# A change to a kernel

A Trainium2 kernel in Tile. Each change is traced through the code before it is run; then its result is given, and at the end why.

## The inputs

From the reference program:

~~~python
D_MODEL = 1024
BATCH = 1
SEQ = 256
DEPTH = 2
PLE_DIM = 256
EPS = 1e-6
CHUNK = 64
ROPE_THETA = 10000.0
RET_HEADS = 4
RET_DK = 128
RET_DV = 256
RET_QK = RET_HEADS * RET_DK
RET_V = RET_HEADS * RET_DV
GDN_HEADS = 8
GDN_DK = 128
GDN_DV = 128
GDN_QK = GDN_HEADS * GDN_DK
GDN_V = GDN_HEADS * GDN_DV
GDN_CONV_DIM = 2 * GDN_QK + GDN_V
CONV_WIDTH = 4
D_FF = 2816
N_EXPERTS = 8
TOP_K = 2
D_FF_EXPERT = 1408
N_DENSE = (DEPTH + 1) // 2
N_MOE = DEPTH // 2
OFF_RQ = RET_QK
OFF_RK = OFF_RQ + RET_QK
OFF_RV = OFF_RK + RET_V
OFF_RG = OFF_RV + RET_V
OFF_GQKV = OFF_RG + GDN_CONV_DIM
OFF_GZ = OFF_GQKV + GDN_V
OFF_GA = OFF_GZ + GDN_HEADS
OFF_GB = OFF_GA + GDN_HEADS
OFF_MG_RET = OFF_GB + D_MODEL
D_IN = OFF_MG_RET + D_MODEL
SPLIT_IDX = (OFF_RQ, OFF_RK, OFF_RV, OFF_RG, OFF_GQKV, OFF_GZ, OFF_GA, OFF_GB, OFF_MG_RET)
D_FF_2 = 4 * D_MODEL
NEG_BIG = -1e30
M_HEADS = 4
M_DIM = D_MODEL // 16
M_WIDTH = M_HEADS * M_DIM
M_CONV = 4
M_CHUNK = 128
A_HEADS = 4
Q_BLOCK = 128
def setup_inputs(seed=0):
    out = dict(first_inputs(seed))
    for name, value in second_inputs(seed + 1).items():
        if name != "x":
            out[name + "_2"] = value
    return out
def setup_inputs(seed=0):
    import zlib
    import numpy as np
    out = dict(_drawn_inputs(seed))
    spreads = {}
    factors = {'norm_ple': 8.0,
     'mlstm_norm_g_2': 8.0,
     'diff_q_norm_g_2': 5.569,
     'diff_k_norm_g_2': 5.584,
     'diff_subln_g_2': 4.465,
     'hgrn_lb_param_2': 2.857,
     'hgrn_norm_g_2': 8.0,
     'norm2_g_2': 2.724}
    for name, (base, spread) in spreads.items():
        noise = np.random.default_rng([zlib.crc32(name.encode()), seed]).standard_normal(out[name].shape)
        drawn = base * np.exp(spread * noise) if base else spread * noise
        out[name] = __import__('jax').numpy.asarray(drawn.astype(out[name].dtype))
    for name, factor in factors.items():
        out[name] = (out[name] * factor).astype(out[name].dtype)
    return out
~~~

## The kernel

This version passes the check below. Parts that the changes do not touch are left out, as marked.

~~~python
import math
from contextlib import ExitStack
import numpy as np
import concourse.bass as bass
import concourse.tile as tile
from concourse import mybir
from concourse._compat import with_exitstack
F32 = mybir.dt.float32
F32R = mybir.dt.float32r
I32 = mybir.dt.int32
BF16 = mybir.dt.bfloat16
AF = mybir.ActivationFunctionType
OP = mybir.AluOpType
AX = mybir.AxisListType
PSUM = bass.MemoryType.PSUM
DRAM = bass.MemoryType.DRAM
D = 1024
T = 256
EPS = 1e-6
def _cols(lo, hi, w=256):
    return [(0, 8, c, w) for c in range(lo, hi, w)]
def _plan():
# ... lines 23 to 39 left out
PLAN = _plan()
def _pack(w, pieces):
    out = []
    for k0, nk, c0, n in pieces:
        b = w[k0 * 128:(k0 + nk) * 128, c0:c0 + n].reshape(nk, 128, n).transpose(1, 0, 2)
        out.append(np.ascontiguousarray(b).reshape(-1))
    return np.concatenate(out)
def _offsets(pieces):
    off, o = {}, 0
    for k0, nk, c0, n in pieces:
        off[k0, c0] = (o, nk, n)
        o += nk * n * 128
    return off
def _consts():
# ... lines 54 to 83 left out
    c["slots"] = np.tile(np.arange(128), (128, 1))
    c["first"] = np.tile(8 - np.arange(8), (128, 1))
# ... lines 86 to 91 left out
CONSTS = _consts()
GROUPS = {
# ... lines 94 to 99 left out
FIRST = ("V0 gt c0 c1 c2 c3 q0 u R0 R1 r0 k0 V1 r1 q1 v0 L q2 q3 v1 v2 m0 "
# ... lines 101 to 103 left out
SECOND = ("hqf aq mvo ak av s s s a s s s a a s a mqk m a m m m hig m s m s a hout m",
          "hqf mvo ak s aq s s av a s s a a s s a a mqk m m m s hig s m m m a hout m")
ROWS = ([f"{n}.{l}" for l in range(2) for n in ("norm_mix", "ret_gn", "norm_ffn", "norm_ple")] + ["norm_final"]
        + [f"{n}.{l}" for l in range(2) for n in ("norm1_g_2", "norm2_g_2")])
class Split:
    def __init__(self, hi, lo):
        self.hi, self.lo = hi, lo
class Tiles:
    def __init__(self, t):
        self.t = t
# ... lines 114 to 126 left out
class Kernel:
    def __init__(self, ctx, tc, A, out):
        self.ctx, self.tc, self.nc, self.A, self.out = ctx, tc, tc.nc, A, out
        p = lambda name, **k: ctx.enter_context(tc.tile_pool(name=name, **k))
# ... lines 131 to 133 left out
        self.wp.tile([128, 16], F32, name="shift", bufs=1)
# ... lines 135 to 137 left out
        self.nm = p("nm", bufs=2)
# ... lines 139 to 147 left out
        self.h = [self.hp.tile([128, D], F32, name=f"h{t}") for t in range(2)]
# ... lines 149 to 154 left out
        self.one1 = self.cst.tile([128, 1], F32, name="one1")
        nc.vector.memset(self.one1, 1.0)
        self.ones = self.cst.tile([128, 128], F32, name="ones")
        nc.vector.memset(self.ones, 1.0)
        self.idb, self.negb, self.nidb = (self.cst.tile([128, 128], BF16, name=n) for n in ("idb", "negb", "nidb"))
# ... lines 160 to 162 left out
    def consts(self, group, pool, queue=None):
        names = GROUPS[group]
        ct = pool.tile([128, sum(CONSTS[k].shape[1] for k in names)], F32, name="c_" + group, bufs=1)
        (queue or self.nc.gpsimd).dma_start(ct, self.A["c_" + group])
        o = 0
        for k in names:
            w = CONSTS[k].shape[1]
            self.c[k] = ct[:, o:o + w]
            o += w
    def piece(self, w, k0, c0, pool=None):
        name = w.split(".")[0]
        if name not in self.off:
            self.off[name] = _offsets(PLAN[name])
        o, nk, n = self.off[name][k0, c0]
        src = self.A[w]
        m = nk * n
        nc = self.nc
        raw = self.ahead.pop((w, k0, c0), None)
        if raw is None:
            if pool is not None:
                raw = pool.tile([128, m], F32, name=f"ahead{c0}")
            elif self.raw is None or self.turn == 0:
                raw = self.wp.tile([128, 2080], F32, name="wraw", bufs=2)
            else:
                raw = self.raw.tile([128, 2048], F32, name="xraw")
            self.turn ^= 1
            nc.sync.dma_start(raw[:, :m], bass.AP(tensor=src.tensor, offset=src.offset + o, ap=[[m, 128], [1, m]]))
        if pool is not None:
            self.ahead[w, k0, c0] = raw
            return
        hs, ls = [], []
        half = max(nk // 2, 1)
        for i in range(nk // half):
            hi = self.wp.tile([128, 1088], F32R, name="whi", bufs=4)
            lo = self.wp.tile([128, 1088], F32R, name="wlo", bufs=4)
            s = slice(i * half * n, (i + 1) * half * n)
            mm = half * n
            nc.scalar.activation(hi[:, :mm], raw[:, s], AF.Copy)
            nc.vector.tensor_tensor(lo[:, :mm], raw[:, s], hi[:, :mm], OP.subtract)
            h3 = hi[:, :mm].rearrange("p (k n) -> p k n", k=half)
            l3 = lo[:, :mm].rearrange("p (k n) -> p k n", k=half)
            for j in range(half):
                hs.append(h3[:, j, :])
                ls.append(l3[:, j, :])
        return hs, ls
    def bank(self, tag="acc", bufs=None):
        return self.ps.tile([128, 512], F32, name=tag, tag=tag, bufs=bufs or 4)
    def gemm_tok(self, x, wt, o, tok, k0=0, start=True, stop=True, passes=(0, 1, 2)):
        nc = self.nc
        hs, ls = wt
        n = len(hs)
        ts = slice(tok * 128, (tok + 1) * 128)
        for j in range(n):
            for i in passes:
                a, b = ((x.hi, hs), (x.lo, hs), (x.hi, ls))[i]
                nc.tensor.matmul(o, a[:, k0 + j, ts], b[j], start=start and i == 0 and j == 0,
                                 stop=stop and i == 2 and j == n - 1)
    def gemm_b(self, x, w, c0, cb, width=256, n=2, tt=False):
        ps = [self.bank("acc") for _ in range(2)]
# ... lines 222 to 236 left out
    def gemm_a(self, x, wt, ps, first=False):
        hs, ls = wt
        N = len(hs)
# ... lines 240 to 249 left out
    def new_split(self):
        hi = self.up.tile([128, 8 * T + 64], F32R, name="uhi")
        lo = self.up.tile([128, 8 * T + 64], F32R, name="ulo")
        return Split(Tiles(hi), Tiles(lo))
    def tsplit(self, src, x, t, nk=8, k0=0, scale=None):
        nc = self.nc
        for b in range(0, nk, 4):
            m = min(4, nk - b)
            ps = self.bank("sm")
            for j in range(m):
                nc.tensor.transpose(ps[:, j * 128:(j + 1) * 128], src[:, (b + j) * 128:(b + j + 1) * 128], self.ident)
            p3 = ps[:, :m * 128].rearrange("p (k n) -> p k n", k=m)
            if k0 + b == 4 and m == 4 and isinstance(x.hi, Tiles):
                p3 = ps[:, :512].rearrange("p (a k n) -> p a k n", a=2, k=2)
            ks, ts = slice(k0 + b, k0 + b + m), slice(t * 128, (t + 1) * 128)
            if scale is None:
                nc.scalar.activation(x.hi[:, ks, ts], p3, AF.Copy)
                nc.vector.tensor_tensor(x.lo[:, ks, ts], p3, x.hi[:, ks, ts], OP.subtract)
            else:
                nc.scalar.activation(x.hi[:, ks, ts], p3, AF.Copy, scale=scale)
                for d in range(2) if len(p3.shape) == 4 else (slice(None),):
                    i = (slice(None), d)
                    nc.vector.scalar_tensor_tensor(x.lo[:, ks, ts][i], p3[i], scale, x.hi[:, ks, ts][i], op0=OP.mult,
                                                   op1=OP.subtract)
    def t4(self):
        return self.nm.tile([128, D], F32, name="t4")
    def load_row(self, name, queue):
        src = self.A[name]
        self.rows[name] = self.nm.tile([128, D], F32, name="row")
        queue.dma_start(self.rows[name], bass.AP(tensor=src.tensor, offset=src.offset, ap=[[0, 128], [1, D]]))
    def row(self, name, queue=None):
        for n in ROWS[ROWS.index(name):][:2]:
            if n not in self.rows:
                self.load_row(n, queue or self.nc.gpsimd)
        return self.rows[name]
    def rsqrt(self, x, n, scale=1.0, eps=EPS, name="rq"):
        nc = self.nc
        tl = lambda i: self.sm.tile([128, n], F32, name=f"{name}{i}_{n}", bufs=4 if n == 1 else 2)
# ... lines 288 to 301 left out
    def mean_sq(self, x, sq=None):
        nc = self.nc
        if sq is None:
            sq = self.t4()
        ss = [self.sm.tile([128, 1], F32, name=f"ss{i}") for i in range(2)]
        for i in range(2):
            cs = slice(i * 512, (i + 1) * 512)
            nc.scalar.activation(sq[:, cs], x[:, cs], AF.Square, scale=1.0 / 32.0, accum_out=ss[i])
        nc.vector.tensor_tensor(ss[0], ss[0], ss[1], OP.add)
        return ss[0]
    def rms(self, t, g, out=None):
        nc = self.nc
        rs = self.rsqrt(self.mean_sq(self.h[t]), 1)
        xn = self.t4() if out is None else out
        for i in range(2):
            cs = slice(i * 512, (i + 1) * 512)
            nc.vector.scalar_tensor_tensor(xn[:, cs], self.h[t][:, cs], rs, g[:, cs], op0=OP.mult, op1=OP.mult)
        return xn
    def norm_t(self, g):
        u = self.new_split()
        for t in range(2):
            self.tsplit(self.rms(t, g), u, t)
        return u
    def norm_later(self, g, rs, xs=None, sq=(None, None), mid=None):
        nc = self.nc
        u = self.new_split()
        for t in range(2):
            x = self.t4()
            if xs is not None:
                xs.append(x)
            for i in range(2):
                cs = slice(i * 512, (i + 1) * 512)
                nc.vector.tensor_tensor(x[:, cs], self.h[t][:, cs], g[:, cs], OP.mult)
                self.tsplit(x[:, cs], u, t, nk=4, k0=4 * i)
            if mid and t == 0:
                mid()
        for t in range(2):
            rs.append(self.rsqrt(self.mean_sq(self.h[t], sq[t]), 1))
        return u
    def along_tokens(self, rs, dg=None, rsT=None):
        nc = self.nc
        if rsT is None:
            rsT = self.mp.tile([128, T], F32, name="rsT", bufs=1)
        if dg is None:
            dg = self.mp.tile([128, T], F32, name="dg", bufs=1)
# ... lines 347 to 353 left out
    def norm_twice(self, g0, g1, rs):
        nc = self.nc
        u = self.new_split()
        for t in range(2):
# ... lines 358 to 369 left out
            rs.append(self.sm.tile([128, 1], F32, name="r01", bufs=2))
            nc.vector.tensor_tensor(rs[t], r0, r1, OP.mult)
        return u
    def mixer(self, l):
        nc, tc = self.nc, self.tc
        with ExitStack() as cx:
            p = lambda name, **k: cx.enter_context(tc.tile_pool(name=name, **k))
            self.mp = p(f"mix{l}", bufs=2)
            self.n2 = 4
            self._mixer(l)
    def t2(self, name):
        return self.mp.tile([128, 512], F32, name=name, tag="t2", bufs=self.n2)
    def _mixer(self, l):
        nc, mp, c = self.nc, self.mp, self.c
        W = f"w_in.{l}"
        one = lambda shape, name, tag=None: mp.tile(shape, F32, name=name, tag=tag or name, bufs=1)
# ... lines 386 to 396 left out
        def loads(q):
            for i, n in enumerate(("a_log", "dt_bias")):
                s = self.A[f"{n}.{l}"]
                q.dma_start(gr[:, i * 8:(i + 1) * 8], bass.AP(tensor=s.tensor, offset=s.offset, ap=[[0, 128], [1, 8]]))
            q.dma_start(convw, self.A[f"conv_w.{l}"])
            s = self.A[f"gdn_gn.{l}"]
            q.dma_start(gdngn, bass.AP(tensor=s.tensor, offset=s.offset, ap=[[1, 128], [1, 1]]))
            self.consts("mixer", mp, q)
        def factors():
            for t in range(2):
                nc.vector.tensor_scalar(rh[t], rs[t], 0.5, None, op0=OP.mult)
                for n in ("cos", "sin"):
                    cs = c[n][:, t * 128:(t + 1) * 128]
                    nc.vector.tensor_scalar(cs, cs, rs[t], None, op0=OP.mult)
            st["rsT"] = self.along_tokens(rs, self.t2("dg"), self.t4()[:, 0:T])
# ... lines 412 to 416 left out
        def gates():
            def cb(t, ps):
                nc.vector.tensor_scalar(gx[:, t, :], ps[:, :8], rs[t], None, op0=OP.mult)
                nc.scalar.activation(beta[:, t * 8:(t + 1) * 8], ps[:, 8:16], AF.Tanh, scale=rh[t])
                nc.scalar.activation(m1[:, t, :242], ps[:, 16:258], AF.Tanh, scale=rh[t])
            self.gemm_b(u, W, 7168, cb, 258, 1)
            st["G"] = self.gates(gx, beta, gr, [g4(f"em{t}", f"e{t}") for t in range(2)])
        hT = {nm: [g4(f"{nm}{t}", f"{nm}{t}") for t in range(2)] for nm in "kqv"}
        qss = one([128, 16], "qss")
        def conv(nm, i):
            G = st["G"]
# ... lines 428 to 492 left out
        def ret_v(i):
            def cb(t, ps):
                nc.scalar.activation(rv[:, t, i * 512:(i + 1) * 512], ps, AF.Copy, scale=rs[t])
            self.gemm_b(u, W, 1024 + i * 512, cb, tt=i == 0 and l == 1)
        def ret(h):
            pS = self.bank("sm")
            nc.tensor.matmul(pS[:, 0:256], rT["k"][:, h, 0:128], rT["q"][:, h, :], start=True, stop=True)
            nc.tensor.matmul(pS[:, 256:384], rT["k"][:, h, 128:256], rT["q"][:, h, 128:256], start=True, stop=True)
            S = self.t2("S")
# ... lines 502 to 510 left out
            for t in range(2):
                bs = self.sm.tile([128, 6], F32, name="bst")
# ... lines 513 to 523 left out
        def ret_gate(i):
            if i == 0:
                st["yr"], st["rgn"] = self.new_split(), self.row(f"ret_gn.{l}")
            def cb(t, ps):
                cs = slice(i * 512, (i + 1) * 512)
                g = self.t2("g")
                nc.scalar.activation(g, ps, AF.Silu, scale=rs[t])
                nc.vector.tensor_tensor(g, g, st["rgn"][:, cs], OP.mult)
                nc.vector.tensor_tensor(ry[:, t, cs], ry[:, t, cs], g, OP.mult)
                self.tsplit(ry[:, t, cs], st["yr"], t, nk=4, k0=4 * i)
            self.gemm_b(u, W, 2048 + i * 512, cb)
        def merge(i):
            if "mg" not in st:
                st["mg"] = t8("mg", "xa")
            a, w = 242 + 258 * i, 258
            b = a + w
            def cb(t, ps):
                if a < 1024:
                    e = min(b, 1024)
                    nc.scalar.activation(m1[:, t, a:e], ps[:, :e - a], AF.Tanh, scale=rh[t])
                if b > 1024:
                    s = max(a, 1024)
                    nc.scalar.activation(st["mg"][:, t, s - 1024:b - 1024], ps[:, s - a:w], AF.Tanh, scale=rh[t])
            self.gemm_b(u, W, 7168 + 16 + a, cb, 258, 1)
        def br_ret(i):
            def cb(t, ps):
                cs = slice(i * 512, (i + 1) * 512)
                nc.vector.scalar_tensor_tensor(m1[:, t, cs], m1[:, t, cs], 1.0, ps, op0=OP.add, op1=OP.mult)
            self.gemm_b(st["yr"], f"w_br_ret.{l}", i * 512, cb)
        def gdn_gate(i):
            if i == 0:
                st["gz"] = t8("gz", "xb")
            def cb(t, ps):
                nc.scalar.activation(st["gz"][:, t, i * 512:(i + 1) * 512], ps, AF.Silu, scale=rs[t])
            self.gemm_b(u, W, 6144 + i * 512, cb)
        def gdn(step):
            if "go" not in st:
                st["go"] = self.gdn_out(st["G"], hT, g4)
            return next(st["go"], None)
        def gated(t):
            if t == 0:
                st["yg"] = self.new_split()
            o = st["G"]["o"][t]
            nc.vector.tensor_tensor(o, o, st["gz"][:, t, :], OP.mult)
            self.tsplit(o, st["yg"], t, scale=gdngn)
        steps = dict(gt=gates, u=lambda: self.gdn_u(st["G"], hT["k"], g4), L=lambda: self.gdn_lanes(st["G"]),
                     k0=lambda: self.gdn_k0(st["G"], hT["k"], g4), lv=lambda: self.gdn_levels(st["G"]))
        for name, f in dict(k=lambda i: conv("k", i), q=lambda i: conv("q", i), v=lambda i: conv("v", i),
                            R=lambda i: rope("qk"[i]), V=ret_v, r=ret, g=ret_gate, m=merge, b=br_ret, z=gdn_gate,
# ... lines 573 to 575 left out
        for i, step in enumerate(FIRST[l].split()):
            steps[step]()
            if i == 0 and l == 0:
                loads(nc.sync)
                self.row("norm_mix.0", nc.sync)
            if i == 0 and l == 1:
                factors()
        xm = self.new_split()
# ... lines 584 to 586 left out
            def cb(t, ps, i=i):
                cs = slice(i * 512, (i + 1) * 512)
                nc.vector.scalar_tensor_tensor(m[t][:, cs], mg[:, t, cs], 1.0, ps, op0=OP.add, op1=OP.mult)
                nc.vector.tensor_tensor(m[t][:, cs], m[t][:, cs], m1[:, t, cs], OP.add)
                self.tsplit(m[t][:, cs], xm, t, nk=4, k0=4 * i, scale=0.5)
            self.gemm_b(st["yg"], f"w_br_gdn.{l}", i * 512, cb)
        for i in range(2):
            def cb(t, ps, i=i):
                cs = slice(i * 512, (i + 1) * 512)
                nc.vector.tensor_tensor(self.h[t][:, cs], self.h[t][:, cs], ps, OP.add)
            self.gemm_b(xm, f"w_out.{l}", i * 512, cb, tt=i == 1)
    def gemm_down(self, x, w, k, acc, start, stop, k0=0):
        self.down_tok(x, self.piece(w, k, 0), acc, (0, 1), start, stop, k0)
    def down_tok(self, x, wt, acc, ts, start, stop, k0=0):
        hs, ls = wt
        width = 512 if isinstance(x.hi, Tiles) else 256
        for t in ts:
            for n in range(0, 1024, width):
                a, b = n % 512, n % 512 + width
                self.gemm_tok(x, ([q[:, n:n + width] for q in hs], [q[:, n:n + width] for q in ls]),
                              acc[t][n // 512][:, a:b], t, k0=k0, start=start and not a, stop=stop and b == 512)
    def last_downs(self, w, parts, acc, scale=None):
        wts = [self.piece(w, k, 0) for _, k, _ in parts]
        for t in range(2):
            for i, (x, _, k0) in enumerate(parts):
                self.down_tok(x, wts[i], acc, (t,), False, i == 1, k0)
            for n in range(2):
                ns = slice(n * 512, (n + 1) * 512)
                h = self.h[t][:, ns]
                if scale is None:
                    self.nc.vector.tensor_tensor(h, h, acc[t][n], OP.add)
                else:
                    self.nc.vector.scalar_tensor_tensor(h, acc[t][n], scale[t], h, op0=OP.mult, op1=OP.add)
    def ple_table(self, l, pt=None):
        nc = self.nc
        if pt is None:
            pt = self.pp.tile([128, 2, T], F32, name="pT", bufs=1)
        nc.gpsimd.dma_start(pt, self.A[f"p.{l}"])
        hi = self.pp.tile([128, 2, T], F32R, name="pThi", bufs=1)
        lo = self.pp.tile([128, 2, T], F32R, name="pTlo", bufs=1)
# ... lines 627 to 629 left out
        ple = self.pp.tile([128, 2, D], F32, name="ple", bufs=1)
        hs, ls = self.piece(f"w_ple.{l}", 0, 0)
        def part(t, n):
            ns = slice(n * 512, (n + 1) * 512)
            ps = self.bank("sm")
            self.gemm_tok(x, ([a[:, ns] for a in hs], [a[:, ns] for a in ls]), ps, t)
            nc.scalar.activation(ple[:, t, ns], ps, AF.Copy)
        return ple, [lambda t=t, n=n: part(t, n) for t in range(2) for n in range(2)]
    def ple(self, l, ple):
# ... lines 639 to 641 left out
        half = self.sm.tile([128, 2], F32, name="half", bufs=1)
# ... lines 643 to 645 left out
            def cb(t, ps, i=i):
                cs = slice(i * 512, (i + 1) * 512)
                g = self.t2("pg")
                nc.scalar.activation(g, ps, AF.Tanh, scale=half[:, t:t + 1])
                nc.vector.scalar_tensor_tensor(g, g, 1.0, ple[:, t, cs], op0=OP.add, op1=OP.mult)
                nc.vector.scalar_tensor_tensor(self.h[t][:, cs], g, 0.5, self.h[t][:, cs], op0=OP.mult, op1=OP.add)
            self.gemm_b(u, f"w_ple_gate.{l}", i * 512, cb, tt=True)
    def ffn(self):
        nc = self.nc
        with self.tc.tile_pool(name="pl0", bufs=1) as self.pp, self.tc.tile_pool(name="ffn", bufs=2) as self.mp:
            rs = []
            ple, parts = self.ple_table(0)
            u = self.norm_later(self.row("norm_ffn.0"), rs, mid=lambda: (parts[0](), parts[1]()))
            for f in parts[2:]:
                f()
# ... lines 661 to 663 left out
            for i in range(11):
                ps = []
                for w in ("ffn_w_gate", "ffn_w_up"):
                    wt = self.piece(w, 0, i * 256)
                    ps.append(self.bank("sm"))
                    self.gemm_a(u, wt, ps[-1], i == 0 and len(ps) == 1)
                    if down:
                        down()
# ... lines 672 to 677 left out
                hi = self.mp.tile([128, 2, T], F32R, name="hhi", bufs=3)
                lo = self.mp.tile([128, 2, T], F32R, name="hlo", bufs=3)
# ... lines 680 to 689 left out
        yield
    def final_norm(self):
        with self.tc.tile_pool(name="fin", bufs=2) as self.mp:
            g = self.row("norm_final")
            for t in range(2):
                self.rms(t, g, self.h[t])
    def moe(self):
        nc = self.nc
        with self.tc.tile_pool(name="pl1", bufs=1) as self.pp:
            with self.tc.tile_pool(name="moe", bufs=2) as self.mp, self.tc.tile_pool(name="xraw", bufs=2) as self.raw:
                self._moe()
            self.raw = None
            yield
            with self.tc.tile_pool(name="plg", bufs=2) as self.mp:
                self.ple(1, self.ple1)
        yield
    def _moe(self):
        nc, mp, c = self.nc, self.mp, self.c
        one = lambda shape, name, dt=F32: mp.tile(shape, dt, name=name, bufs=1)
        self.consts("moe", mp)
        rt = one([128, 8, 8], "router")
        nc.gpsimd.dma_start(rt, self.A["router"])
        rhi, rlo = one([128, 8, 8], "rhi", F32R), one([128, 8, 8], "rlo", F32R)
        nc.vector.tensor_copy(rhi, rt)
        nc.vector.tensor_tensor(rlo, rt, rhi, OP.subtract)
        rs, xn = [], []
        uk = [(one([128, D], f"ukh{t}", F32R), one([128, D], f"ukl{t}", F32R)) for t in range(2)]
        self.ple1, parts = self.ple_table(
            1, mp.tile([128, 1408], F32, name="pT", tag="hh", bufs=1)[:, 0:2 * T].rearrange("p (k n) -> p k n", k=2))
        parts[0]()
        u = self.norm_later(self.row("norm_ffn.1"), rs, xn, [lo for _, lo in uk])
        for f in parts[1:3]:
            f()
        lg, lT = one([128, 2, 8], "lg"), mp.tile([128, 1408], F32, name="lT", tag="hh", bufs=1)[0:8, 0:T]
        pl, pt = self.bank("acc"), self.bank("sm")
        for t in range(2):
            ts = slice(t * 128, (t + 1) * 128)
            n = 0
            for a, b in ((u.hi, rhi), (u.hi, rlo), (u.lo, rhi)):
                for j in range(8):
                    nc.tensor.matmul(pl[0:8, ts], b[:, j, :], a[:, j, ts], start=n == 0, stop=n == 23)
                    n += 1
        nc.vector.tensor_copy(lT, pl[0:8, :T])
        for t in range(2):
            nc.tensor.transpose(pt[:, t * 8:(t + 1) * 8], lT[:, t * 128:(t + 1) * 128], self.ident[0:8, 0:8])
            nc.vector.tensor_scalar(lg[:, t, :], pt[:, t * 8:(t + 1) * 8], rs[t], None, op0=OP.mult)
        for t in range(2):
            hi, lo = uk[t]
            nc.scalar.activation(hi, xn[t], AF.Copy)
            nc.vector.tensor_tensor(lo, xn[t], hi, OP.subtract)
        first = c["first"][:, None, :].to_broadcast([128, 2, 8])
        mx, oh = [one([128, 2], f"mx{i}") for i in range(2)], [one([128, 2, 8], f"oh{i}") for i in range(2)]
        w, wm = one([128, 2, 8], "w"), one([128, 2], "wm")
        bc = lambda x: x[:, :, None].to_broadcast([128, 2, 8])
        for i in range(2):
            nc.vector.tensor_reduce(mx[i], lg, axis=AX.X, op=OP.max)
            nc.vector.tensor_tensor(w, lg, bc(mx[i]), OP.is_equal)
            nc.vector.tensor_tensor(w, w, first, OP.mult)
            nc.vector.tensor_reduce(wm, w, axis=AX.X, op=OP.max)
            nc.vector.tensor_tensor(oh[i], w, bc(wm), OP.is_equal)
            if i == 0:
                nc.vector.scalar_tensor_tensor(lg, oh[0], -3e38, lg, op0=OP.mult, op1=OP.add)
        sel = one([128, 2, 8], "sel")
        nc.vector.tensor_tensor(sel, oh[0], oh[1], OP.add)
        pp = self.bank("sm")
        nc.tensor.matmul(pp[:, 0:16], c["tri"], sel.rearrange("p t e -> p (t e)"), start=True, stop=True)
        nc.tensor.matmul(pp[:, 16:32], self.ones, sel.rearrange("p t e -> p (t e)"), start=True, stop=True)
        parts[3]()
        e, gw = one([128, 2], "e"), one([128, 2, 8], "gw")
        nc.vector.tensor_tensor(e, mx[1], mx[0], OP.subtract)
        nc.scalar.activation(e, e, AF.Exp)
        r = one([128, 2], "r")
        nc.vector.tensor_scalar(r, e, 1.0, None, op0=OP.add)
        nc.vector.reciprocal(r, r)
        nc.vector.tensor_tensor(e, e, r, OP.mult)
        nc.vector.tensor_tensor(gw, oh[0], bc(r), OP.mult)
        nc.vector.tensor_tensor(w, oh[1], bc(e), OP.mult)
        nc.vector.tensor_tensor(gw, gw, w, OP.add)
        rhl = one([128, 2, 2], "rhl", F32R)
        for t in range(2):
            nc.vector.tensor_copy(rhl[:, t, 0:1], rs[t])
            nc.vector.tensor_tensor(rhl[:, t, 1:2], rs[t], rhl[:, t, 0:1], OP.subtract)
        ghl = one([128, 2, 8, 2], "ghl", F32R)
        nc.vector.tensor_copy(ghl[:, :, :, 0], gw)
        nc.vector.tensor_tensor(ghl[:, :, :, 1], gw, ghl[:, :, :, 0], OP.subtract)
        pos, cnt = one([128, 2, 8], "pos"), one([128, 8], "cnt")
        tot = one([128, 2, 8], "tot")
        nc.vector.tensor_copy(tot, pp[:, 16:32].rearrange("p (t e) -> p t e", t=2))
        nc.vector.tensor_copy(pos, pp[:, 0:16].rearrange("p (t e) -> p t e", t=2))
        nc.vector.tensor_tensor(pos[:, 1, :], pos[:, 1, :], tot[:, 0, :], OP.add)
        nc.vector.tensor_tensor(cnt, tot[:, 0, :], tot[:, 1, :], OP.add)
        nc.vector.tensor_tensor(pos, pos, sel, OP.mult)
        self.experts(uk, pos, ghl, rhl, 0)
        most, mosti = one([128, 1], "most"), one([128, 1], "mosti", I32)
        nc.vector.tensor_reduce(most, cnt, axis=AX.X, op=OP.max)
        nc.vector.tensor_copy(mosti, most)
        self.piece("w_ple_gate.1", 0, 0, self.pp)
        n = nc.values_load(mosti[0:1, 0:1], min_val=0, max_val=256)
        with self.tc.If(n > 128):
            self.experts(uk, pos, ghl, rhl, 1)
    def experts(self, uk, pos, ghl, rhl, s):
        nc, mp, c = self.nc, self.mp, self.c
        ps1 = mp.tile([128, 16], F32, name="ps1", bufs=1)
        nc.vector.tensor_scalar(ps1, pos.rearrange("p t e -> p (t e)"), -1.0 - 128 * s, None, op0=OP.add)
        x = self.gather(uk, pos, ghl, rhl, ps1, 0)
        scatter = None
        for e0 in range(0, 8, 2):
            xe, gs, PT = x
            out = []
            for e in range(2):
                hh = mp.tile([128, 1408], F32, name="hh", tag="hh", bufs=1)
                for i in range(4):
                    if i == 2 and e == 0 and scatter:
                        scatter()
                    ps = []
                    for w in ("exp_w_gate", "exp_w_up"):
                        ps.append(self.bank("acc"))
                        for k in (0, 4):
                            wt = self.piece(f"{w}.{e0 + e}", k, i * 352)
                            self.gemm_tok(xe, wt, ps[-1][:, :352], e, k0=k, start=k == 0, stop=k == 4)
                    cs = slice(i * 352, (i + 1) * 352)
                    nc.scalar.activation(hh[:, cs], ps[0][:, :352], AF.Silu, scale=gs[e][:, 1:2])
                    nc.vector.scalar_tensor_tensor(hh[:, cs], ps[1][:, :352], gs[e][:, 1:2], hh[:, cs], op0=OP.mult, op1=OP.mult)
                hT = Split(mp.tile([128, 11, 128], F32R, name="hThi", bufs=1), mp.tile([128, 11, 128], F32R, name="hTlo", bufs=1))
                self.tsplit(hh, hT, 0, nk=11)
                if e == 0 and e0 < 6:
                    x = self.gather(uk, pos, ghl, rhl, ps1, e0 + 2)
                py = [self.bank("acc") for _ in range(2)]
                for k in range(0, 11, 2):
                    hs, ls = self.piece(f"exp_w_down.{e0 + e}", k, 0)
                    for n in range(2):
                        ns = slice(n * 512, (n + 1) * 512)
                        self.gemm_tok(hT, ([a[:, ns] for a in hs], [a[:, ns] for a in ls]), py[n], 0, k0=k, start=k == 0,
                                      stop=k == 10)
                y = Split(mp.tile([128, D], F32R, name="yhi"), mp.tile([128, D], F32R, name="ylo"))
                for n in range(2):
                    ns = slice(n * 512, (n + 1) * 512)
                    nc.scalar.activation(y.hi[:, ns], py[n], AF.Copy, scale=gs[e][:, 0:1])
                    nc.vector.scalar_tensor_tensor(y.lo[:, ns], py[n], gs[e][:, 0:1], y.hi[:, ns], op0=OP.mult,
                                                   op1=OP.subtract)
                out.append(y)
            def scatter(PT=PT, out=out):
                for t in range(2):
                    for n in range(2):
                        ns = slice(n * 512, (n + 1) * 512)
                        po = self.bank("sm")
                        i = 0
                        for e in range(2):
                            for y in (out[e].hi, out[e].lo):
                                nc.tensor.matmul(po, PT[:, e, t * 128:(t + 1) * 128], y[:, ns], start=i == 0, stop=i == 3)
                                i += 1
                        nc.vector.tensor_tensor(self.h[t][:, ns], self.h[t][:, ns], po, OP.add)
        scatter()
    def gather(self, uk, pos, ghl, rhl, ps1, e0):
        nc, mp, c = self.nc, self.mp, self.c
        P, PT = [], mp.tile([128, 2, T], F32R, name="PT")
        for t in range(2):
            p = mp.tile([128, 2, 128], F32R, name=f"P{t}", bufs=1)
            for e in range(2):
                nc.vector.tensor_scalar(p[:, e, :], c["slots"], ps1[:, t * 8 + e0 + e:t * 8 + e0 + e + 1], None,
                                        op0=OP.is_equal)
            P.append(p)
        pt = self.bank("sm")
        for e in range(2):
            for t in range(2):
                nc.tensor.transpose(pt[:, (e * 2 + t) * 128:(e * 2 + t + 1) * 128], P[t][:, e, :].bitcast(F32), self.ident)
        nc.scalar.activation(PT, pt.rearrange("p (e n) -> p e n", e=2), AF.Copy)
        xe = self.new_split()
        for i, dst in ((0, xe.hi), (1, xe.lo)):
            for k in range(0, 8, 2):
                pg = self.bank("sm")
                for j in range(2):
                    ks = slice((k + j) * 128, (k + j + 1) * 128)
                    for t in range(2):
                        nc.tensor.matmul(pg[:, j * 256:(j + 1) * 256], uk[t][i][:, ks], P[t], start=t == 0, stop=t == 1)
                nc.scalar.activation(dst[:, k:k + 2, :], pg.rearrange("p (k n) -> p k n", k=2), AF.Copy)
        gs = []
        for e in range(2):
            pg = self.bank("sm")
            for t in range(2):
                nc.tensor.matmul(pg[:, 0:2], P[t][:, e, :], ghl[:, t, e0 + e, :], start=t == 0, stop=t == 1)
            for t in range(2):
                nc.tensor.matmul(pg[:, 2:4], P[t][:, e, :], rhl[:, t, :], start=t == 0, stop=t == 1)
            g2 = self.sm.tile([128, 2], F32, name="gs")
            g3 = self.sm.tile([128, 2, 2], F32, name="g3")
            nc.vector.tensor_copy(g3, pg[:, 0:4].rearrange("p (a b) -> p a b", a=2))
            nc.vector.tensor_tensor(g2, g3[:, :, 0], g3[:, :, 1], OP.add)
            gs.append(g2)
        return xe, gs, PT
    def log1p_exp_neg_abs(self, x, shape):
        nc = self.nc
        n = shape[1]
        s = [self.sm.tile(shape, F32, name=f"sp{i}_{n}", bufs=1) for i in range(3)]
        z, u, e = s
        nc.vector.scalar_tensor_tensor(z, x, -1.0, x, op0=OP.mult, op1=OP.max)
        nc.scalar.activation(z, z, AF.Exp, scale=-1.0)
        nc.vector.tensor_scalar(u, z, 1.0, None, op0=OP.add)
        nc.vector.scalar_tensor_tensor(e, u, -1.0, z, op0=OP.add, op1=OP.subtract)
        nc.scalar.activation(z, u, AF.Ln)
        nc.vector.reciprocal(u, u)
        nc.vector.tensor_tensor(e, e, u, OP.mult)
        nc.vector.tensor_tensor(z, z, e, OP.subtract)
        return z
    def gates(self, gx, beta, gr, em):
        nc, mp = self.nc, self.mp
        self.tc.keep_in_program_order(nc.scalar.preload_act_table_set("natural_log_exp_and_others"))
        ga = mp.tile([128, 16], F32, name="ga", bufs=1)
        g3 = ga.rearrange("p (t h) -> p t h", t=2)
        nc.vector.tensor_tensor(g3, gx, gr[:, None, 8:16].to_broadcast([128, 2, 8]), OP.add)
        sp = self.log1p_exp_neg_abs(ga, [128, 16])
        nc.vector.scalar_tensor_tensor(sp, ga, 0.0, sp, op0=OP.max, op1=OP.add)
        ea = mp.tile([128, 8], F32, name="ea", bufs=1)
        nc.scalar.activation(ea, gr[:, 0:8], AF.Exp)
        s3 = sp.rearrange("p (t h) -> p t h", t=2)
        nc.vector.scalar_tensor_tensor(g3, s3, -1.0, ea[:, None, :].to_broadcast([128, 2, 8]), op0=OP.mult, op1=OP.mult)
        nc.vector.tensor_scalar(beta, beta, 0.5, 0.5, op0=OP.mult, op1=OP.add)
        pg = self.bank("sm")
        nc.tensor.matmul(pg[:, 0:16], self.c["tri"], ga, start=True, stop=True)
        nc.tensor.matmul(pg[:, 16:32], self.ones, ga, start=True, stop=True)
        gc = mp.tile([128, 32], F32, name="gc", bufs=1)
        nc.vector.tensor_copy(gc, pg[:, :32])
        dl = mp.tile([128, 16], F32, name="dl", bufs=1)
        nc.vector.tensor_tensor(dl, gc[:, 16:32], gc[:, 0:16], OP.subtract)
        nc.scalar.activation(dl, dl, AF.Exp)
        eg = mp.tile([128, 16], F32, name="eg", bufs=1)
        nc.scalar.activation(eg, gc[:, 0:16], AF.Exp)
        ngc = mp.tile([128, 16], F32, name="ngc", bufs=1)
        nc.vector.tensor_scalar(ngc, gc[:, 0:16], -1.0, None, op0=OP.mult)
        for t in range(2):
            for b in range(2):
                pr = self.bank("sm")
                for j in range(4):
                    h = b * 4 + j
                    js = slice(j * 128, (j + 1) * 128)
                    nc.tensor.matmul(pr[:, js], ga[:, t * 8 + h:t * 8 + h + 1].to_broadcast([128, 128]), self.c["tri"],
                                     start=True, stop=False)
                    nc.tensor.matmul(pr[:, js], self.negb, self.idb, start=False, stop=True)
                for j in range(4):
                    h = b * 4 + j
                    nc.scalar.activation(em[t][:, h * 128:(h + 1) * 128], pr[:, j * 128:(j + 1) * 128], AF.Exp,
                                         bias=ngc[:, t * 8 + h:t * 8 + h + 1])
        return dict(em=em, beta=beta, dl=dl, eg=eg)
    def gdn_u(self, G, kT, g4):
        nc, mp = self.nc, self.mp
        U = mp.tile([128, 16, 128], F32, name="U", bufs=1)
        G["U"] = U
        kk = mp.tile([128, 16], F32, name="kk", bufs=1)
# ... lines 937 to 953 left out
        col = lambda n: mp.tile([128, 16], F32, name=n, bufs=1)
# ... lines 955 to 967 left out
        scr = self.dr.tile([16, 4, 32, 32], F32, name="scrU", bufs=2)
# ... lines 969 to 971 left out
        L = self.t4()
# ... lines 973 to 975 left out
    def gdn_k0(self, G, kT, g4):
        nc = self.nc
        k0 = g4("k0tok", "ra")
        G["k0"] = k0
        for b in range(2):
            pt = self.bank("sm")
            for j in range(4):
                h = b * 4 + j
                nc.tensor.transpose(pt[:, j * 128:(j + 1) * 128], kT[0][:, h * 128:(h + 1) * 128], self.ident)
            nc.vector.tensor_tensor(k0[:, b * 512:(b + 1) * 512].rearrange("p (h d) -> p h d", h=4),
                                    pt.rearrange("p (h d) -> p h d", h=4),
                                    G["dl"][:, b * 4:(b + 1) * 4, None].to_broadcast([128, 4, 128]), OP.mult)
    def gdn_lanes(self, G):
        nc, mp = self.nc, self.mp
        U, L = G["U"], G["L"]
# ... lines 991 to 1000 left out
        scr = self.dr.tile([16, 4, 32, 2, 16], F32, name="scrX", bufs=2)
# ... lines 1002 to 1004 left out
    def gdn_levels(self, G):
        nc, mp = self.nc, self.mp
        U, scr = G["U"], G["scr"]
        XA = mp.tile([128, 16, 64], F32, name="XA", bufs=1)
        nc.vector.memset(XA[0:32, :, 32:64], 0.0)
        Xc = mp.tile([128, 16, 32], F32, name="Xc", bufs=1)
# ... lines 1011 to 1048 left out
    def gdn_out(self, G, hT, g4):
# ... lines 1050 to 1065 left out
        R = v[0]
        S = qs = None
        for t in range(2):
# ... lines 1069 to 1089 left out
            if t == 0:
                S = g4("S", "rb")
                for b in range(2):
# ... lines 1093 to 1096 left out
                    nc.scalar.activation(S[:, bs(b)], pS, AF.Copy)
            o = g4(f"o{t}", ("q0", "e0")[t])
            sq = self.t4()
            for b in range(2):
# ... lines 1101 to 1110 left out
            ss = self.sm.tile([128, 8], F32, name="oss")
# ... lines 1112 to 1120 left out
    def sig_log(self, x, n, sg=None):
        nc = self.nc
        L = self.t2("L")[:, :n]
        if sg is None:
            sg = self.t2("sg")[:, :n]
        nc.scalar.activation(sg, x, AF.Exp, scale=-1.0)
        nc.scalar.activation(L, sg, AF.Ln, bias=self.one1)
        nc.scalar.activation(sg, L, AF.Exp, scale=-1.0)
        return L, sg
    def colx(self, name, n, k=1, o=0):
        src = self.A[name]
        r = self.mp.tile([128, 1], F32, name="q_" + name.split(".")[0], bufs=1)
        for i in range(k):
            self.nc.gpsimd.dma_start(r[i * n:(i + 1) * n, :], bass.AP(tensor=src.tensor, offset=src.offset + o, ap=[[1, n], [1, 1]]))
        return r
    def rowx(self, name, n, o=0):
        src = self.A[name]
        r = self.mp.tile([128, n], F32, name="r_" + name.split(".")[0], bufs=1)
        self.nc.gpsimd.dma_start(r, bass.AP(tensor=src.tensor, offset=src.offset + o, ap=[[0, 128], [1, n]]))
        return r
    def second(self, l):
        self.n2 = 5
        with self.tc.tile_pool(name=f"sec{l}", bufs=2) as self.mp:
            self._second(l)
    def _second(self, l):
        nc, mp, c = self.nc, self.mp, self.c
        W = f"w_in_2.{l}"
        self.consts("second", mp)
        one = lambda shape, name, dt=F32: mp.tile(shape, dt, name=name, bufs=1)
# ... lines 1150 to 1167 left out
        for nm in "qk":
# ... lines 1169 to 1235 left out
        def g_a(nm, c0):
            aT[nm] = one([128, 4, T], "a" + nm)
            def cb(t, ps, nm=nm):
# ... lines 1239 to 1241 left out
                ss = self.sm.tile([128, 8], F32, name="ass")
# ... lines 1243 to 1253 left out
                a, b = (mp.tile([128, 8, 16], F32, name=n, bufs=2) for n in ("ropa", "ropb"))
# ... lines 1255 to 1265 left out
        def g_av():
            def cb(t, ps):
                nc.scalar.activation(av[:, t, :], ps, AF.Copy, scale=rs[t])
            self.gemm_b(u, W, 2056, cb)
# ... lines 1270 to 1290 left out
        def g_hig():
            def cb(t, ps):
                nc.scalar.activation(hv[:, t, :], ps[:, 0:256], AF.Copy, scale=rs[t])
                x = self.t2("hx")[:, 0:256]
                nc.vector.tensor_scalar(x, ps[:, 256:512], rs[t], -85.0, op0=OP.mult, op1=OP.max)
                _, sg = self.sig_log(x, 256)
                nc.vector.tensor_tensor(hg[:, t, :], x, sg, OP.mult)
            self.gemm_b(u, W, 3080, cb)
        def c_hout():
# ... lines 1300 to 1309 left out
            ss = self.sm.tile([128, 8], F32, name="hss")
# ... lines 1311 to 1319 left out
        for step in SECOND[l].split():
            if step in gen:
                next(gen[step], None)
            elif step == "mvo":
                g_mvo()
                G = self.mlstm_gates(mg, gb, negb, nidb, one)
# ... lines 1326 to 1365 left out
    def hgrn_scores(self, hT, S2):
        nc, c = self.nc, self.c
        q3, k3, B3 = hT[:, 0], hT[:, 1], hT[:, 2]
        E = self.t2("E")
# ... lines 1370 to 1385 left out
        for i, b in enumerate((64, 32, 16, 8, 4, 2, 1, 0)):
            if b:
                E = self.t2("E")
                v = lambda x: x.rearrange("p (g s i) -> p g s i", s=2, i=b)
                G = 256 // b
# ... lines 1391 to 1460 left out
    def mlstm_out(self, G, mT, mv, mo, mng, mix, xm, one):
# ... lines 1462 to 1465 left out
        for h in range(4):
            pa, ct = h % 2, h // 2
            if not pa:
                two = [self.bank("sm") for _ in range(2)]
                for o, x, y in ((slice(0, 256), slice(0, 128), slice(0, 256)), (slice(256, 384), slice(128, 256), slice(128, 256))):
# ... lines 1471 to 1494 left out
        ss = self.sm.tile([128, 8], F32, name="mss")
# ... lines 1496 to 1507 left out
    def attention(self, aT, av, ars, idb, negb, nlam, sub, mix, xm, one):
# ... lines 1509 to 1511 left out
        for h in range(4):
            hs = slice(h * 128, (h + 1) * 128)
            p = self.mp.tile([128, 2, 384], F32, name="pp")
            a = self.mp.tile([128, 384], F32, name="aa")
            mx = self.sm.tile([128, 2, 3], F32, name="amx")
            nb = self.sm.tile([128, 2, 2], F32, name="anb")
            w = self.sm.tile([128, 2, 2], F32, name="aw")
# ... lines 1519 to 1542 left out
            def tail(h=h, hs=hs, a=a):
                pt = self.bank("sm")
                for j in range(3):
                    nc.tensor.transpose(pt[:, j * 128:(j + 1) * 128], a[:, j * 128:(j + 1) * 128], self.ident)
                at = self.mp.tile([128, 384], F32, name="at")
                nc.scalar.activation(at, pt[:, 0:384], AF.Copy)
                po = self.bank("sm")
                nc.tensor.matmul(po[:, 0:128], at[:, 0:128], av[:, 0, hs], start=True, stop=True)
                nc.tensor.matmul(po[:, 128:256], at[:, 128:256], av[:, 0, hs], start=True, stop=False)
                nc.tensor.matmul(po[:, 128:256], at[:, 256:384], av[:, 1, hs], start=False, stop=True)
                for t in range(2):
                    nc.scalar.activation(mix[t][:, 256 + h * 128:256 + (h + 1) * 128], po[:, t * 128:(t + 1) * 128], AF.Copy)
# ... lines 1555 to 1557 left out
        for t in range(2):
# ... lines 1559 to 1562 left out
            ss = self.sm.tile([128, 4], F32, name="ass4")
# ... lines 1564 to 1572 left out
    def ffn2(self, l):
        nc = self.nc
        with self.tc.tile_pool(name=f"ff2{l}", bufs=2) as self.mp:
            rs = []
            u = self.norm_later(self.row(f"norm2_g_2.{l}"), rs)
            rs2 = [self.sm.tile([128, 1], F32, name="rs2", bufs=2) for _ in range(2)]
# ... lines 1579 to 1582 left out
            for i in range(16):
# ... lines 1584 to 1592 left out
                hi = self.mp.tile([128, 2, T], F32R, name="hhi", bufs=3)
                lo = self.mp.tile([128, 2, T], F32R, name="hlo", bufs=3)
# ... lines 1595 to 1602 left out
    def finish(self):
        for t in range(2):
            for n, q in ((0, self.nc.sync), (512, self.nc.scalar)):
                q.dma_start(self.out[t * 128:(t + 1) * 128, n:n + 512], self.h[t][:, n:n + 512])
# ... lines 1607 to 1610 left out
            def first(l=l, g=g):
                g["it"] = self.moe() if l else self.ffn()
                gens.append(g["it"])
                next(g["it"])
# ... lines 1615 to 1627 left out
def tile_two_blocks(ctx: ExitStack, tc: tile.TileContext, A, out, stop=None, start=None):
    Kernel(ctx, tc, A, out).run(stop, start)
# ... lines 1630 to 1658 left out
_OUT = ((T, D), "float32")
def kernel(**inputs):
# ... lines 1661 to 1664 left out
    for name, a in layout(inputs).items():
        n = "in_" + name.replace(".", "_")
        arrays[n] = a
        A[name] = nc.dram_tensor(n, a.shape, mybir.dt.from_np(a.dtype), kind="ExternalInput").ap()
    out = nc.dram_tensor("out_0", _OUT[0], mybir.dt.from_np(np.dtype(_OUT[1])), kind="ExternalOutput").ap()
    with tile.TileContext(nc, schedule_with_timeline_sim=True) as tc:
        tile_two_blocks(tc, A, out)
    r = run_bass_kernel_spmd(nc, [arrays], core_ids=[0])
    return r.results[0]["out_0"].reshape(1, T, D)
~~~

## The check

Each version is built for the chip and then run in the instruction-level simulator with its race detector on. The run must end, and the outputs must be finite and agree with the reference within bounds. A version can fail by a data race, a semaphore race, a deadlock, NaN or inf, wrong values, a read of memory that it has not written, or a refusal by the build. The simulator fills memory that was never written with NaN and refuses most reads of bytes that still belong to an earlier tile. Tile gives a tile its slot at its first write; tiles of one tag take their slots in the order in which the code first writes them, while other ready work may be reordered; a deadlock over slots is found when the kernel is built. The race detector takes semaphore waits and drains, with what follows from them, as order. Queue order serves between TensorE's matmuls and transposes, except in the row-tile case below; on another engine it does not order a compute instruction's write after an earlier compute instruction's read, whatever the distance. It also counts as data races, when nothing orders them, two engines on one PSUM bank and 32-partition quadrant, reads included; two matmuls from different row tiles of one tiling mode into one bank and quadrant; and two Pool instructions in which different Q7 cores both read or both write the same 16 partitions, the cores being counted from each operand's start partition. A wait on an engine's compute instruction covers its earlier compute instructions. Most reads of SBUF or PSUM bytes last written under another tensor's name are refused, padding included.

## Change 1, to the kernel above

~~~diff
--- before.py
+++ after.py
@@ -779,17 +779,18 @@
         nc.vector.tensor_tensor(pos[:, 1, :], pos[:, 1, :], tot[:, 0, :], OP.add)
         nc.vector.tensor_tensor(cnt, tot[:, 0, :], tot[:, 1, :], OP.add)
         nc.vector.tensor_tensor(pos, pos, sel, OP.mult)
-        self.experts(uk, pos, ghl, rhl, 0)
         most, mosti = one([128, 1], "most"), one([128, 1], "mosti", I32)
         nc.vector.tensor_reduce(most, cnt, axis=AX.X, op=OP.max)
         nc.vector.tensor_copy(mosti, most)
+        def rest():
+            n = nc.values_load(mosti[0:1, 0:1], min_val=0, max_val=256)
+            with self.tc.If(n > 128):
+                self.experts(uk, pos, ghl, rhl, 1)
+        self.experts(uk, pos, ghl, rhl, 0, rest)
         self.piece("w_ple_gate.1", 0, 0, self.pp)
-        n = nc.values_load(mosti[0:1, 0:1], min_val=0, max_val=256)
-        with self.tc.If(n > 128):
-            self.experts(uk, pos, ghl, rhl, 1)
-    def experts(self, uk, pos, ghl, rhl, s):
+    def experts(self, uk, pos, ghl, rhl, s, mid=None):
         nc, mp, c = self.nc, self.mp, self.c
-        ps1 = mp.tile([128, 16], F32, name="ps1", bufs=1)
+        ps1 = mp.tile([128, 16], F32, name=f"ps1{s}", bufs=1)
         nc.vector.tensor_scalar(ps1, pos.rearrange("p t e -> p (t e)"), -1.0 - 128 * s, None, op0=OP.add)
         x = self.gather(uk, pos, ghl, rhl, ps1, 0)
         scatter = None
@@ -812,7 +813,7 @@
                     nc.vector.scalar_tensor_tensor(hh[:, cs], ps[1][:, :352], gs[e][:, 1:2], hh[:, cs], op0=OP.mult, op1=OP.mult)
                 hT = Split(mp.tile([128, 11, 128], F32R, name="hThi", bufs=1), mp.tile([128, 11, 128], F32R, name="hTlo", bufs=1))
                 self.tsplit(hh, hT, 0, nk=11)
-                if e == 0 and e0 < 6:
+                if e == 0 and e0 < 6 and not (mid and e0 == 2):
                     x = self.gather(uk, pos, ghl, rhl, ps1, e0 + 2)
                 py = [self.bank("acc") for _ in range(2)]
                 for k in range(0, 11, 2):
@@ -839,6 +840,11 @@
                                 nc.tensor.matmul(po, PT[:, e, t * 128:(t + 1) * 128], y[:, ns], start=i == 0, stop=i == 3)
                                 i += 1
                         nc.vector.tensor_tensor(self.h[t][:, ns], self.h[t][:, ns], po, OP.add)
+            if mid and e0 == 2:
+                scatter()
+                scatter = None
+                mid()
+                x = self.gather(uk, pos, ghl, rhl, ps1, e0 + 2)
         scatter()
     def gather(self, uk, pos, ghl, rhl, ps1, e0):
         nc, mp, c = self.nc, self.mp, self.c
~~~

### Trace

1. Inventory of the diff.
   - `_moe`: `most`/`mosti` and their two Vector instructions move above `self.experts(..., 0, ...)`. The load of `mosti` and the `tc.If` go into `rest()`, passed as `mid`. The prefetch `piece("w_ple_gate.1", 0, 0, self.pp)` now follows everything.
   - `experts`: gains `mid`. The tile `ps1` (64 bytes a partition, bufs=1) becomes `ps10` or `ps11`.
   - `experts`: the early gather is skipped when `mid` is set and `e0 == 2`.
   - `experts`: after the pair `e0 == 2` with `mid`: `scatter()`, `scatter = None`, `mid()`, then `gather(..., ps1, 4)`.

2. Moved reduction. `cnt` is written by `tensor_tensor(cnt, tot[:, 0, :], tot[:, 1, :], OP.add)` three lines earlier, and `most` reduces it to [128, 1]. `mosti` takes the int32 copy. These are SBUF tiles on Vector, legal as before. A [P, 1] result read by the next Vector instruction is the case where the Trainium skill's Vector engine page says DRAIN alone gives stale data and a semaphore is needed. The pair `most` then `mosti` are plain tile accesses outside any critical section, so the read-after-write is tracked and gets its wait. `one(...)` makes both bufs=1 under their own names and nothing writes them again, so the later load reads a settled value.

3. The Python path for s=0, `mid` set.
   - `e0=0`: `x` is gather(0). At e=0, `not (mid and e0 == 2)` is true, so gather(2) replaces `x`; `xe, gs, PT` still name pair 0. `scatter` is defined over pair 0. The new block is skipped.
   - `e0=2`: `x` unpacks to pair 2. At e=0, i=2, `scatter()` adds pair 0. gather(4) is skipped. After e=1, `scatter` is redefined over pair 2 and called, set to None, `mid()` runs, and `x` becomes gather(4).
   - `e0=4`: unpacks gather(4). At i=2 `scatter` is None, so nothing repeats. At e=0 gather(6) is made, and `scatter` covers pair 4.
   - `e0=6`: at i=2 pair 4 is added; there is no further gather; the final `scatter()` adds pair 6.
   Every pair is added exactly once: 0, 2, 4, 6.

4. The inner call, s=1. `mid` is None, so `not (None and ...)` is true and the new block is never entered. No recursion occurs. Its `x`, `scatter` and `out` are locals of its own frame, so the outer frame keeps its state. The old sequence of gathers 0, 2, 4, 6 holds.

5. Question: does the inner pass overwrite something the outer pass still needs? Among the tiles live across the `If` are `uk`, `ghl`, `rhl`, `c["slots"]`, `self.ident`, `self.h`, `self.ple1` and `ps1` of s=0. The first group is only read in `experts`. With one shared tag of bufs=1, s=1 would wait for the s=0 tile, whose later read by gather(4) writes `P0` and `P1`, tiles that take their slots in code order behind the inner pass's, and so lies after the `If`: a cycle. The rename `name=f"ps1{s}"` gives separate slots. `ps10` is written before gather(0) and `ps11` by its own `tensor_scalar` inside the `If`. The suspicion closes on that line.

6. Question: can rotating tiles hold a slot over the `If`? `yhi`/`ylo` have two slots; pair 2 fills both and its scatter reads them before `mid()`. `PT` has two: PT(0) was last read by the scatter at `e0=2, i=2`, PT(2) by the scatter just before `mid()`. `P0`/`P1` have one and are last read in gather(2). `hh` was last read by `tsplit`, and `hThi` and `hTlo` were consumed by the down projection. `gs` is last read by the `y` evacuation, and `uhi`/`ulo` by the gate and up products. Had gather(4) stayed early, `xe`, `gs` and `PT` would be live over the block; its skip removes that. The inner pass starts with none of these rotating tiles outstanding. After it, gather(4) takes slots whose inner readers are all earlier in code order. No cycle is visible.

7. Middle trip of slots after the `If`. If n ≤ 128 the branch is not run, yet gather(4) still takes the next `PT` slot. gather(4) writes all of `p[:, e, :]`, the whole of `PT`, and both splits over k=0..7 before pair 4 reads them. No value created only inside the branch is read outside, except additions into `self.h`, which was already initialised. `ps11` has no reader outside. Unwritten reads close.

8. Weight stream. One expert takes 4·2·2 + 6 = 22 pieces, so a full pass takes 176, an even number, and `self.turn` has the same parity before and after the inner pass. Raw widths are 4·352 = 1408 and at most 2·1024 = 2048, within both 2080 and 2048. The `w_ple_gate.1` prefetch has its own `pp` tile and key; it still precedes the `yield` and `self.ple`. The inner pass cannot pop it because its keys are `exp_w_*`. The `gemm_b` call on `w_ple_gate` in `ple` consumes it, and the key is registered before `ple` either way.

9. PSUM. The added early scatter takes four `sm` banks in turn, each with a four-matmul group, start at i=0 and stop at i=3, then a Vector addition to `h`. The neighbours are the `y` evacuations before and the branch after; tile tracking orders bank users across engines. `acc` banks `py` were already read into `y`. gather(4) opens its groups with start at t=0 in each column range; the j=1 group's start clears bits of the finished j=0 group, which accumulates no more. The Trainium skill's PSUM page makes clearing harmful only to open groups, so this closes.

10. Values. s=0 covers positions 1 to 128 and s=1 129 to 256, and `ps1` carries `-1 - 128*s` in each tile. `uk` came from `xn`, not from the `h` being updated, so adding s=1 before pairs 4 and 6 changes only fp32 summation order. The router weights and `rhl` are fixed earlier. A token's two experts still each contribute once.

11. Branch and space. The load now sits between pair 2 and gather(4); all engines wait for an old, finished `mosti`. Work following an `If` on shared tags also occurs in the `ple` path, but here more tags continue; nothing printed breaks them. The added tile is 64 bytes before padding, while the pool totals are left out, so no sum can be formed. Parts of `run` and `ple` and most pool sizes in `__init__` are unseen.

12. Weighing. No certain fault was found. The riskiest new access is the read of `ps10` by gather(4) after the branch, closed by the per-pass name; next is slot rotation across a skipped branch, closed by the scatter before `mid()` and the delayed gather. Residual risk lies in the builder's handling of a mid-stream `If` and in unseen space. The forecast is a pass.

Verdict before the run: it passes the check (chance of passing: 85 in 100).

### Result

The version passed the check.

## Why change 1 passed

A near version deadlocked:

~~~text
DeadlockException: Deadlock detected!
Tile row_20476 (needed by I-20477, InstDMACopy from kernel.py::279) is waiting for a slot of tag 'row' (without tag= or offset=, a tile's tag is its name) of pool 'nm' (bufs=2); all of that tag's slots are held by row_10724, row_20138.
Tile ps1_13247 (needed by I-13246, BassTileConditionalBlock from kernel.py::787) is waiting for a slot of tag 'ps1' (without tag= or offset=, a tile's tag is its name) of pool 'moe' (bufs=1); all of that tag's slots are held by ps1_10936.
If the tiles on a line above must be live at the same time, raise bufs= for their tag or give some of them another tag.
[cut]
~~~

From that version to this one:

~~~diff
--- before.py
+++ after.py
@@ -791,5 +791,5 @@
     def experts(self, uk, pos, ghl, rhl, s, mid=None):
         nc, mp, c = self.nc, self.mp, self.c
-        ps1 = mp.tile([128, 16], F32, name="ps1", bufs=1)
+        ps1 = mp.tile([128, 16], F32, name=f"ps1{s}", bufs=1)
         nc.vector.tensor_scalar(ps1, pos.rearrange("p t e -> p (t e)"), -1.0 - 128 * s, None, op0=OP.add)
         x = self.gather(uk, pos, ghl, rhl, ps1, 0)
~~~

The easiest place to break is `ps1`. After `mid()` the outer pass runs `self.gather(uk, pos, ghl, rhl, ps1, e0 + 2)`, so the s=0 tile stays live across the `tc.If`, whose inner `experts(..., 1)` makes its own `ps1` with bufs=1. The name `f"ps1{s}"` gives the passes separate tags, so neither waits for the other's slot.

The near version kept one name. Its message says `ps1_13247`, needed by the `BassTileConditionalBlock`, waits while `ps1_10936` holds the only slot. The holder's release needs the outer gathers, which the code places after the block and whose `P0` and `P1` take their slots in code order behind the inner pass's: a cycle. By the rules of the check, a tile takes its slot at first write and a cycle over slots is found at build. The `row` line, both slots held by `row_10724` and `row_20138`, is likely later work stuck behind it, though the message is cut.

The rotating tiles are kept free by `scatter()` before `mid()` and by skipping the early gather when `mid and e0 == 2`, so the outer `P0`, `P1`, `PT`, `yhi` and `ylo` have had their last reads before the block. Values hold because each pair is scattered once and `uk` comes from `xn`, not from the changing `h`.

On a chip. No chip run of this version is shown, and a pass in the simulator leaves that open.

The trace in hindsight. The forecast was right. Step 5 decided it, predicting the exact cycle that the near version's message shows: one shared `ps1` slot, wanted inside the block and read again after it. Steps 3 and 6 supply the rest: pairs 0, 2, 4, 6 are each scattered once, and the rotating tiles are read before `mid()`. Recounted: 4·2·2 + 6 = 22 pieces an expert, 176 a pass. Step 11's remarks on engines waiting at the load and on the `ple` path rested on a guess and partly left-out lines. The result settles its doubts about space and about a branch in mid-stream, as far as the build and the simulator go.

To carry over. When a conditional call of the same helper is moved into the middle of that helper's outer run, list each tile the outer run reads after the block, and check that the inner run does not need a slot of that tile's tag which the outer tile still holds.
